# A change to a kernel

A Trainium2 kernel in raw Bass. Each change is traced through the code before it is run; then its result is given, and at the end why.

## The inputs

From the reference program:

~~~python
D_MODEL = 1024
BATCH = 1
SEQ = 256
DEPTH = 1
D_MIX = D_MODEL
GLA_HEADS = 4
GLA_DV = (D_MIX // 2) // GLA_HEADS
GLA_DK = GLA_DV // 2
GLA_LOWRANK = 16
GLA_TAU = 16.0
GLA_CHUNK = 16
ATT_HEADS = 8
ATT_HD = (D_MIX - GLA_HEADS * GLA_DV) // ATT_HEADS
DILATIONS = ((128, 1), (512, 4), (2048, 16))
ATT_BLOCK = 128
N_GROUPS = 4
EXPERTS_PER_GROUP = 8
N_EXPERTS = N_GROUPS * EXPERTS_PER_GROUP
TOP_K = 2
D_FF_EXPERT = 512
MOE_BLOCK = 128
EPS = 1e-6
GLA_QK = GLA_HEADS * GLA_DK
GLA_V = GLA_HEADS * GLA_DV
ATT_W = ATT_HEADS * ATT_HD
IN_SIZES = (GLA_QK, GLA_QK, GLA_V, GLA_V, GLA_LOWRANK, ATT_W, ATT_W, ATT_W)
IN_SPLITS = tuple(sum(IN_SIZES[:i + 1]) for i in range(len(IN_SIZES) - 1))
IN_COLS = sum(IN_SIZES)
CTX_LEN = 256
GRID_W = 64
CHUNK = 64
HG_DK = 128
HG_HEADS = D_MODEL // HG_DK
HG_DV = D_MODEL // HG_HEADS
HG_FDIM = HG_HEADS * HG_DK
HG_VDIM = HG_HEADS * HG_DV
ML_HEADS = 4
ML_DV = D_MODEL // ML_HEADS
ML_DK = ML_DV // 2
ML_QKDIM = ML_HEADS * ML_DK
def setup_inputs(seed=0):
    out = dict(first_inputs(seed))
    for name, value in second_inputs(seed + 1).items():
        if name != "x":
            out[name + "_2"] = value
    return out
def setup_inputs(seed=0):
    import zlib
    import numpy as np
    out = dict(_drawn_inputs(seed))
    spreads = {}
    factors = {'router_group_b': 6.566,
     'router_expert_b': 3.429,
     'ctx_2': 2.771,
     'b_ada_2': 2.693,
     'norm1_g_2': 8.0,
     'norm2_g_2': 11.787,
     'hg_lb_logits_2': 6.852,
     'hg_norm_g_2': 8.0,
     'ml_conv_b_2': 64.0,
     'ml_norm_g_2': 44.694,
     'b_group_2': 20.003,
     'b_router_2': 46.504,
     'final_norm_g_2': 7.995,
     'ml_conv_w_2': 6.702}
    for name, (base, spread) in spreads.items():
        noise = np.random.default_rng([zlib.crc32(name.encode()), seed]).standard_normal(out[name].shape)
        drawn = base * np.exp(spread * noise) if base else spread * noise
        out[name] = jnp.asarray(drawn.astype(out[name].dtype))
    for name, factor in factors.items():
        out[name] = (out[name] * factor).astype(out[name].dtype)
    return out
~~~

## The kernel

This version passes the check below. Parts that the changes do not touch are left out, as marked.

~~~python
from contextlib import ExitStack, contextmanager
import concourse.bass as bass
from concourse import mybir
ALU = mybir.AluOpType
ACT = mybir.ActivationFunctionType
AX_X = mybir.AxisListType.X
F32 = mybir.dt.float32
I32 = mybir.dt.int32
U8 = mybir.dt.uint8
P = 128
D = 1024
T = 256
TT = T // P
KD = D // P
EPS = 1e-6
BANK = 512
LEVELS = (1, 2, 4, 8, 16, 32, 64)
GH, GDK, GDV, GLR = 4, 64, 128, 16
AH, AHD = 8, 64
HH, HDK, HDV = 8, 128, 128
# ... lines 21 to 24 left out
FF = 512
# ... lines 26 to 30 left out
        self.sem, self.n = sem, 0
# ... lines 32 to 38 left out
def phase(nc, tag):
    sems = []
    with ExitStack() as st:
        def sb(name, shape, dt=F32):
            return st.enter_context(nc.sbuf_tensor(tag + name, shape, dt))
        def sem(name):
            sems.append(nc.alloc_semaphore(tag + name))
            return sems[-1]
# ... lines 47 to 49 left out
def setup(nc, stack):
    c = Core()
    c.nc = nc
    def sb(name, shape, dt=F32):
        return stack.enter_context(nc.sbuf_tensor(name, shape, dt))
    c.ring = sb("weight_ring", [P, 6, KD * FF])
    c.h = sb("residual", [P, TT, D])
    c.ident = sb("ident", [P, P])
    c.ones = sb("ones", [P, P])
# ... lines 59 to 61 left out
    c.modc = sb("modulation_columns", [P, 2, 2 * KD])
# ... lines 63 to 68 left out
    c.egain, c.eshift = (sb("expert_" + x, [P, 2, KD]) for x in ("gain", "shift"))
    c.ps = stack.enter_context(nc.psum_tensor("ps", [P, 8, BANK], F32))
    c.vch = Chain(stack.enter_context(nc.semaphore("vector_steps")))
    c.ach = Chain(stack.enter_context(nc.semaphore("scalar_steps")))
    c.pch = Chain(stack.enter_context(nc.semaphore("pool_steps")))
    def arrivals(tag, n):
        return [stack.enter_context(nc.semaphore(f"{tag}{i}")) for i in range(n)]
    c.s_e1, c.s_e2 = arrivals("experts_1_in", 7), arrivals("experts_2_in", 10)
    c.s_m2 = arrivals("mixer_2_in", 4)
    c.s_small = stack.enter_context(nc.semaphore("small_in"))
    c.s_gain = stack.enter_context(nc.semaphore("expert_gain_in"))
# ... lines 80 to 82 left out
    c.S = c.states[:, 0:2 * D].rearrange("p (d n) -> p d n", d=2)
# ... lines 84 to 89 left out
def both_ways(eng, dst, src, sem):
    nonc = dict(allow_slow_non_contiguous=True)
    eng.dma_start(dst[:, 0, :], by_col(src), **nonc).then_inc(sem, 16)
    eng.dma_start(dst[:, 1, :], src.rearrange("o (p k) -> p (o k)", k=KD), **nonc).then_inc(sem, 16)
# ... lines 94 to 112 left out
def piece(c, slot, n=FF, k=KD):
    return c.ring[:, slot, 0:k * n].rearrange("p (k n) -> p k n", k=k)
def load_one(c, sp, sems, u, which, W, e=None, third=None):
    e = bass.ds(u, 1) if e is None else e
    slot = 3 * u + which
# ... lines 118 to 121 left out
    dst = c.ring[:, slot, :] if u < 2 else third[:, which, :]
    sp.dma_start(dst.rearrange("p (o n) -> p o n", o=1), src).then_inc(sems[slot], 16)
def load_cols(c, sp, sems, slot, w, a):
    sp.dma_start(piece(c, slot), w[0, :, a:a + 512].rearrange("(k p) n -> p k n", p=P)).then_inc(sems[slot], 16)
# ... lines 126 to 128 left out
def mixer1(c, t, mod):
# ... lines 130 to 136 stand in the diff
        gcol = sb("gcol", [P, KD])
# ... lines 138 to 154 left out
        AT = sb("AT", [P, GH, 4, P])
        cnt = sb("cnt", [P, TT, T])
        add = sb("add", [P, TT, T])
# ... lines 158 to 163 left out
        catG, catA = nT[:, 0:4], nT[:, 4:8]
        mc = sb("mod_c", [P, KD, 2])
        mcs = sb("mod_silu", [P, KD, 64])
        mpart = sb("mod_part", [P, BANK])
# ... lines 168 to 176 stand in the diff
        Mf = M[:].rearrange("p x c n -> p (x c n)")
        dist, part = Mf[:, 0:T].bitcast(I32), Mf[:, T:2 * T].bitcast(I32)
        junk = Dl[:].rearrange("p x c n -> p (x c n)")
        s_x, s_gain, s_lrw, s_gn = [sem(f"x_in{i}") for i in range(TT)], sem("gain_in"), sem("lowrank_in"), sem("gla_gain_in")
        s_w = [sem(f"w_in{i}") for i in range(6)]
# ... lines 182 to 191 left out
        s_PT, s_PTe, s_pv, s_pvtk = (sem(x) for x in ("PT_done", "PT_ready", "pv_done", "pv_taken"))
# ... lines 193 to 199 stand in the diff
               [("N", 4, 0), ("N", 4, 1), ("N", 5, 0), ("N", 5, 1)]
        NJ = len(jobs)
# ... lines 202 to 208 stand in the diff
            slots.append(slots[read_order[x - 6]])
        for s_, x in zip((3, 4, 0, 1, 2, 5), [WO, WO + 1] + read_order[NX - 6:]):
            label[slots[x]] = s_
        slots = [label[s_] for s_ in slots]
        nth = [slots[:x].count(slots[x]) + 1 for x in range(NX)]
        def has_come(x):
            return s_w[slots[x]], 16 * nth[x]
        def read(x):
            return (s_proj, done_with[x]) if x < 6 else (s_mpart, x - ADA + 1)
        block = st.enter_context(nc.Block())
        @block.sync
        def _(sp):
# ... lines 221 to 223 left out
            def load(x, w, a):
                if x >= 6:
                    sp.wait_ge(*read(read_order[x - 6]))
                sp.dma_start(piece(c, slots[x]), w[0, :, a:a + 512].rearrange("(k p) n -> p k n", p=P)).then_inc(s_w[slots[x]], 16)
# ... lines 228 to 241 left out
        def _(pool):
# ... lines 243 to 247 left out
            pool.dma_start(mc[:, :, 0], t["c_2"].rearrange("o (k p) -> p (o k)", p=P), allow_slow_non_contiguous=True).then_inc(s_mc, 16)
            pool.dma_start(mc[:, :, 1], t["c_ctx_2"].rearrange("(k p) -> p k", p=P), allow_slow_non_contiguous=True).then_inc(s_mc, 16)
            pool.iota(col, [[1, P]], base=0, channel_multiplier=0).then_inc(s_iota, 1)
            pool.iota(row, [[0, P]], base=0, channel_multiplier=1).then_inc(s_iota, 1)
            pool.memset(c.ones[:], 1.0).then_inc(s_iota, 1)
            pool.wait_ge(s_stat, 1)
            pool.wait_ge(s_zero, 1)
            pool.tensor_tensor(stat[:, 1, 0:TT], stat[:, 0, 0:TT], c.neg_half[:, 0:TT], ALU.pow).then_inc(s_rstd, 1)
# ... lines 256 to 262 stand in the diff
            both_ways(pool, c.egain, t["norm2_g"], c.s_gain)
# ... lines 264 to 267 left out
        def _(pe):
            pe.wait_ge(s_ident, 1)
            pe.wait_ge(s_n, 2)
            for b in range(4):
                for q in range(4):
                    k, tt = 2 * b + q // 2, q % 2
                    last = pe.transpose(ps[:, b, q * P:(q + 1) * P], n[:, tt, k * P:(k + 1) * P], c.ident[:])
                last.then_inc(s_tr, 1)
            def project(j, ks=range(KD)):
                kind, x, i = jobs[j]
                bank = 4 + j % 2
                if j >= 2 and ks[0] == 0:
                    pe.wait_ge(s_evac, j - 1)
                if kind in "TN" and i == 0:
                    pe.wait_ge(*has_come(x))
                w = piece(c, slots[x]) if kind in "TN" else None
                if kind == "z":
                    pe.wait_ge(s_evac, LR)
                    pe.wait_ge(s_lrw, 96)
                    last = pe.matmul(ps[:, bank, 0:T], w_gate[:, i * P:(i + 1) * P], lrT[:], start=True, stop=True)
                else:
                    if kind == "lr":
                        pe.wait_ge(s_lrw, 96)
                    for k in ks:
# ... lines 292 to 294 left out
                        if kind == "T":
                            last = pe.matmul(ps[:, bank, 0:T], w[:, k, i * P:(i + 1) * P], nT[:, k, :], start=first, stop=end)
                        elif kind == "N":
                            last = pe.matmul(ps[:, bank, :], nT[:, k, i * P:(i + 1) * P], w[:, k, :], start=first, stop=end)
                        else:
                            j4 = k % 4
                            last = pe.matmul(ps[32 * j4:32 * j4 + 32, bank, 0:T], w_lr[:, k, :], nT[:, k, :], start=(k < 4), stop=(k >= 4))
                if kind == "z" or ks[-1] == KD - 1:
                    last.then_inc(s_proj, 1)
            def scores(it, heads, bank):
                w = (it + 1) * P
                for a in heads:
                    r = slice((a % 2) * 64, (a % 2) * 64 + 64)
                    q = (a - heads[0]) // 2
                    last = pe.matmul(ps[:, bank + a % 2, q * w:(q + 1) * w], aqT[r, a // 2, it * P:(it + 1) * P],
                                     akT[r, a // 2, 0:w], start=True, stop=True)
                last.then_inc(s_S, 1)
            def p_transposes(g):
# ... lines 313 to 318 left out
                for q in range(4):
                    last = pe.transpose(ps[:, g % 4, q * P:(q + 1) * P], src[:, half * 4 + q, jt * P:(jt + 1) * P], c.ident[:])
                last.then_inc(s_PT, 1)
            def weighted_values():
                pe.wait_ge(s_PTe, len(PT_GROUPS))
                pe.wait_ge(s_evac, NJ)
                for hh in range(4):
                    for it in range(TT):
                        for jt in range(it + 1):
                            for par in range(2):
# ... lines 329 to 331 left out
                                last = pe.matmul(ps[par * 64:par * 64 + 64, 4 + hh // 2, at:at + P], av[:, jt, a * AHD:(a + 1) * AHD], p,
                                                 start=(jt == 0), stop=(jt == it))
                    if hh % 2:
                        last.then_inc(s_pv, 1)
            def level(l):
# ... lines 337 to 343 left out
                for hh in range(2):
                    for tile in range(TT if l < NLV else 1):
                        for par in range(2):
# ... lines 347 to 355 left out
                            last = pe.matmul(o, a, b, start=True, stop=True)
                last.then_inc(s_A, 1)
            def mod_piece(i):
                pe.wait_ge(*has_come(ADA + i))
# ... lines 360 to 366 stand in the diff
                    j = k % 4
                    last = pe.matmul(ps[32 * j:32 * j + 32, 7, :], mcs[:, k, 32 - 2 * i:64 - 2 * i], w[:, k, :],
                                     start=(i == 0 and k < 4), stop=(i == NP_ - 1 and k >= 4), skip_group_check=True)
                last.then_inc(s_mpart, 1)
            def mod_total():
                pe.wait_ge(s_mptk, 1)
                for q in range(4):
# ... lines 374 to 381 stand in the diff
            pe.wait_ge(s_evac, 8)
# ... lines 383 to 388 left out
            mod_piece(0)
            for j in range(11, 16):
                project(j)
            mod_piece(1)
# ... lines 393 to 395 left out
            mod_piece(2)
            project(17)
            level(0)
            mod_piece(3)
# ... lines 400 to 425 stand in the diff
                    for jt in range(i2 + 1):
# ... lines 427 to 445 stand in the diff
                    last = pe.transpose(ps[:, 2 + tt, k * P:(k + 1) * P], n[:, tt, k * P:(k + 1) * P], c.ident[:])
                last.then_inc(s_ctr, 1)
            for tt in range(TT):
                pe.wait_ge(s_cT, tt + 1)
                for half in range(2):
                    merge(tt, half, range(4)).then_inc(s_mix, 1)
        @block.scalar
        def _(act):
            link = lambda ins: c.ach(act, ins)
            nonc = dict(allow_slow_non_contiguous=True)
            act.dma_start(gcol[:], t["norm1_g"].rearrange("o (k p) -> p (o k)", p=P), **nonc).then_inc(s_gain, 16)
# ... lines 457 to 464 left out
            act.activation(n[:, 1, :], h[:, 1, :], ACT.Copy, scale=stat[:, 1, 1:2]).then_inc(s_n, 1)
            act.wait_ge(s_gain, 16)
# ... lines 467 to 471 left out
            def take(j):
                kind, x, i = jobs[j]
                bank = 4 + j % 2
# ... lines 475 to 499 left out
            act.activation(mcs[:, :, 32:34], mc[:], ACT.Silu).then_inc(s_mcs, 1)
# ... lines 501 to 512 left out
            for g, (it, jt, half) in enumerate(PT_GROUPS):
# ... lines 514 to 516 left out
                act.activation(dst, ps[:, g % 4, :].rearrange("p (a n) -> p a n", a=4), ACT.Copy).then_inc(s_PTe, 1)
# ... lines 518 to 524 stand in the diff
            level(5)
            take(20)
            level(6)
            for b in range(2):
                act.wait_ge(s_pv, b + 1)
# ... lines 530 to 549 stand in the diff
            dve.memset(w_lr[:], 0.0).then_inc(s_lrz, 1)
# ... lines 551 to 563 left out
            dve.wait_ge(s_gain, 16)
# ... lines 565 to 682 left out
def context(c, t, sb, sem, nT, sq, wide):
    ps = c.ps
# ... lines 685 to 698 left out
    nth, used = {}, {6: 0, 7: 0}
# ... lines 700 to 710 left out
    half = sb("ctx_w", [P, 2, KD * 256])
# ... lines 712 to 738 left out
    s_w, s_row = [sem(f"ctx_w_in{i}") for i in range(2)], [sem(f"ctx_row_in{i}") for i in range(2)]
# ... lines 740 to 772 left out
        for tt in range(TT):
# ... lines 774 to 778 left out
        for tt in range(TT):
# ... lines 780 to 932 left out
        link = lambda ins: c.vch(dve, ins)
# ... lines 934 to 936 left out
        link = lambda ins: c.vch(dve, ins)
# ... lines 938 to 1016 left out
def moe(c, t, w, last):
    nc, ps, h = c.nc, c.ps, c.h
    with phase(nc, w["tag"]) as (st, sb, sem):
# ... lines 1020 to 1023 left out
        mod, ready = w.get("mod"), w.get("ready")
# ... lines 1025 to 1030 left out
        if ready:
            nT, sq = third[:, 1, 0:KD * T].rearrange("p (k n) -> p k n", k=KD), third[:, 0, 0:D]
        else:
            nT = sb("nT", [P, KD, T])
# ... lines 1035 to 1062 left out
        slot = sb("slot", [P, 2, TT])
# ... lines 1064 to 1096 left out
        s_table, s_pad, s_part, s_ptk = sem("block_table"), sem("router_padded"), sem("logit_parts"), sem("parts_taken")
# ... lines 1098 to 1416 left out
        def _(dve):
# ... lines 1418 to 1617 left out
            for tt in range(TT):
                dst = n[:, tt, :]
# ... lines 1620 to 1629 stand in the diff
        NLV = len(LEVELS) + 1
# ... lines 1631 to 1634 left out
        S, C, mctx, lb, oml = c.S, c.C, c.mctx, c.lb, c.oml
        by_k = lambda v: v.rearrange("p (k n) -> p k n", k=KD)
        nT, nTp = by_k(c.three[:, 2, 0:KD * T]), by_k(c.three[:, 2, KD * T:])
        yaT, Vb = by_k(c.three[:, 1, 0:KD * T]), c.three[:, 1, KD * T:]
        Qb = c.three[:, 0, :]
        qT = yaT
        FT = sb("FT", [P, 4128 + 2048])
        misc = sb("misc", [P, 1536])
# ... lines 1643 to 1647 left out
        AT = s5.rearrange("p (a q n) -> p a q n", a=HH, q=4)
# ... lines 1649 to 1660 left out
        LI, LF, az, MM = (FT[0:MH, 4128 + 512 * i:4128 + 512 * i + 512].rearrange("p (d n) -> p d n", d=2) for i in range(4))
        raw = FT[0:16, 4128 + 1536:4128 + 1536 + T]
# ... lines 1663 to 1666 left out
        gate_m = Qb[:, 0:2 * D].rearrange("p (t n) -> p t n", t=TT)
        y_m = Qb[:, 2 * D:4 * D].rearrange("p (t n) -> p t n", t=TT)
# ... lines 1669 to 1674 stand in the diff
        yT = FT[:, 0:2048].rearrange("p (a n) -> p a n", a=KD)
        tmp = FT[:, 2080:2592].rearrange("p (b n) -> p b n", b=2)
        g1, hx = FT[:, 2592:3616], FT[:, 3616:4128]
        RW = 2 * NE
        hT, spare = nT, nTp[:].rearrange("p k n -> p (k n)")
# ... lines 1680 to 1686 left out
        nbT = sb("nbT", [P, 3, HH])
# ... lines 1688 to 1692 left out
        cols = s5[:, 3872:3920].rearrange("p (q t d a) -> p q t d a", q=3, t=TT, d=2)
# ... lines 1694 to 1699 stand in the diff
        s_lbd, s_q, s_qtk, s_p, s_ptk, s_e, s_f, s_kd = (sem(a) for a in (
# ... lines 1701 to 1711 left out
        s_rw, s_rpad, s_shw, s_shp, s_rb, s_rwg = (sem("router_" + a) for a in ("in", "padded", "shift_wide", "shift_done", "bias_in", "scaled"))
# ... lines 1713 to 1718 left out
        def queries_of(l, x, tile):
            L = 2 ** (l - 1)
            at = Qm[:, 0, x, tile * P:(tile + 1) * P]
            runs = [[2 * L, P // (2 * L)], [HH * T + L, 2], [1, L]]
            return bass.AP(at.tensor, at.offset, [list(at.ap[0])] + [r_ for r_ in runs if r_[1] > 1])
        munits = [(d, a) for a in range(MH) for d in range(2)]
        FILL = (3, 3, 3, 3, 3, 3, 3, 3)
# ... lines 1726 to 1736 stand in the diff
                return s_p, 4 * (p - 2) + 4
            if p < 10:
                return s_t, 2 * (p - 6) + 2
            if p < 12:
                return s_x, 4 * (p - 10) + 4
            if p < 16:
                return s_v, 2 * (p - 12) + 2
            if p < 22:
                return s_fl, 4 * (p - 16) + 4
            return s_B, 4 * (p - 22) + 4
# ... lines 1747 to 1754 stand in the diff
            load_one(c, sp, c.s_e2, 2, 0, W, third=c.three)
# ... lines 1756 to 1768 left out
        def _(pool):
            link = lambda ins: c.pch(pool, ins)
            b = t["b_in_2"]
            def bias_row(q):
                a = M2_PIECES[(6, 7, 8, 9, 12, 13, 14, 15)[q]][1]
                pool.dma_start(bv[:, q % 2, :], row_view(b, a, a + 512)).then_inc(s_bv[q % 2], 16)
            pool.tensor_scalar(mcol[:, 1, :], c.modc[:, 0, KD:2 * KD], 1.0, None, ALU.add).then_inc(s_gm, 1)
# ... lines 1776 to 1781 stand in the diff
            link(pool.memset(tri[:], 1.0))
# ... lines 1783 to 1787 left out
            pool.wait_ge(s_nTd, 4)
# ... lines 1789 to 1795 stand in the diff
            pool.wait_ge(s_iM, 4)
# ... lines 1797 to 1802 left out
            pool.tensor_tensor(stat[:, 1, :], stat[:, 0, :], c.neg_half[:], ALU.pow).then_inc(s_yr, 1)
# ... lines 1804 to 1810 stand in the diff
                bias_row(q)
# ... lines 1812 to 1818 left out
            pool.tensor_tensor(halves, c.ident[:, 0:RW], c.ident[:, RW:P], ALU.add).then_inc(s_rpad, 1)
            pool.wait_ge(c.s_gain, 3 * GAIN)
# ... lines 1821 to 1826 stand in the diff
            pool.tensor_tensor(c.egain[:], c.egain[:], escale, ALU.mult).then_inc(s_eg, 1)
# ... lines 1828 to 1838 left out
        def _(pe):
# ... lines 1840 to 1853 left out
            def forget(j):
                w = arrived(pe, 2 + j // 4) if j % 4 == 0 else piece(c, slot_of(2 + j // 4))
                if j < 4:
                    pe.wait_ge(s_qtk, j + 1)
                else:
                    pe.wait_ge(s_ptk, j - 3)
                for k in range(KD):
                    mm = pe.matmul(ps[:, 4 + j % 4, 0:T], w[:, k, (j % 4) * P:(j % 4 + 1) * P], nT[:, k, :], start=(k == 0), stop=(k == KD - 1))
                mm.then_inc(s_p, 1)
# ... lines 1863 to 1870 stand in the diff
                    mm = pe.matmul(ps[:, 6 + j % 2, :], nT[:, k, tile * P:(tile + 1) * P], w[:, k, :], start=(k == 0), stop=(k == KD - 1))
                mm.then_inc(s_t, 1)
            def unit(m):
# ... lines 1874 to 1876 left out
                else:
                    pe.wait_ge(s_M, 2 * (l - 1) + hg + 1)
                    if l < NLV:
                        pe.wait_ge(s_km, 12 + 4 * hg if l == 1 else 2 * HH + 2 * (l - 2) + hg + 1)
                if m >= 3:
                    pe.wait_ge(s_Atk, m - 2)
                for q in range(4):
                    x = hg * 4 + q
                    for tile in range(TT):
# ... lines 1886 to 1889 left out
                        elif l < NLV:
                            a, b = (K1 if l == 1 else Km)[:, x, this], queries_of(l, x, tile)
                        else:
# ... lines 1893 to 1902 stand in the diff
                if 0 < s_ < NU // 2 - 1:
                    tokens(s_)
            def qk(j):
                w = arrived(pe, 10 + j // 4) if j % 4 == 0 else piece(c, slot_of(10 + j // 4))
# ... lines 1907 to 1939 left out
            def values(j):
                i, tile = 12 + j // 2, j % 2
                w = arrived(pe, i) if tile == 0 else piece(c, slot_of(i))
                if j >= 4:
                    pe.wait_ge(s_vtk, j - 3)
                elif j == 1:
                    pe.wait_ge(s_xtk, 8)
                for k in range(KD):
                    mm = pe.matmul(ps[:, j % 4, :], nTp[:, k, tile * P:(tile + 1) * P], w[:, k, :], start=(k == 0), stop=(k == KD - 1))
                mm.then_inc(s_v, 1)
# ... lines 1950 to 1957 left out
            for j in range(2, 6):
                values(j)
            pe.wait_ge(s_ex, 3)
            pe.wait_ge(s_ya, 4)
            for q, src in enumerate((LI, az, LF)):
                for tile in range(TT):
                    for d in range(2):
# ... lines 1965 to 1970 stand in the diff
                if a:
# ... lines 1972 to 1980 left out
            def filler(f):
                i, j = divmod(f, 4)
                w = arrived(pe, 16 + i) if j == 0 else piece(c, slot_of(16 + i))
                if f >= 2:
                    pe.wait_ge(s_flt, f - 1)
                rhs = nT if i < 4 else yaT
# ... lines 1987 to 1989 left out
            pe.wait_ge(s_qk, 1)
# ... lines 1991 to 1996 stand in the diff
                if m + 1 < len(munits):
# ... lines 1998 to 2080 left out
        def _(act):
            act.activation(n[:, 1, :], h[:, 1, :], ACT.Copy, scale=c.hsq[:, 1:2]).then_inc(s_n1, 1)
            act.wait_ge(s_gm, 2)
            for b in (0, 2):
                act.wait_ge(s_tr, b + 1)
                for k in (2 * b, 2 * b + 1):
                    act.activation(nT[:, k, :], ps[:, b, (k % 2) * T:(k % 2 + 1) * T], ACT.Identity,
                                   scale=mcol[:, 0, k:k + 1], bias=c.modc[:, 0, k:k + 1]).then_inc(s_nTa, 1)
            act.wait_ge(s_n, 1)
            act.wait_ge(s_r1, 1)
# ... lines 2091 to 2096 stand in the diff
                act.activation(K1[:, a, d::2], K[:, d, a, d::2], ACT.Copy).then_inc(s_km, 1)
            for j in range(8):
                act.wait_ge(s_q, j + 1)
                act.activation(qT[:, j, :], ps[:, (j + 4) % 8, 0:T], ACT.Silu, bias=bT[:, 0, j:j + 1]).then_inc(s_qtk, 1)
            for j in range(2 * HH):
                d, a = divmod(j, HH)
# ... lines 2103 to 2105 left out
                act.activation(K[:, d, a, :], z, ACT.Sigmoid, scale=-1.0, bias=nbT[:, 1 + d, a:a + 1]).then_inc(s_ptk, 1)
                if j >= 2:
# ... lines 2108 to 2113 stand in the diff
                    act.wait_ge(s_kr, 2 * (l - 2) + hg + 1)
                    hs = slice(hg * 4, hg * 4 + 4)
                    halves = lambda v: v.rearrange("p c (b s e) -> p (c b) s e", s=2, e=2 ** (l - 1))
                    for d in range(2):
                        ins = act.activation(halves(Km[:, hs, :])[:, :, d, :], halves(K[:, d, hs, :])[:, :, d, :], ACT.Copy)
# ... lines 2119 to 2121 left out
            act.activation(gate, gate_in, ACT.Silu).then_inc(s_silu, 1)
# ... lines 2123 to 2131 left out
            act.activation(LI, ps[0:MH, 0, :].rearrange("p (d n) -> p d n", d=2), ACT.Copy).then_inc(s_rows, 1)
            act.activation(LF, ps[0:MH, 4, :].rearrange("p (d n) -> p d n", d=2), ACT.Copy).then_inc(s_rows, 1)
# ... lines 2134 to 2144 left out
            for b in range(4):
                act.wait_ge(s_ytr, b + 1)
# ... lines 2147 to 2152 stand in the diff
                d, a = munits[m]
# ... lines 2154 to 2167 left out
            for m, (d, a) in enumerate(munits):
                for tile in range(TT):
# ... lines 2170 to 2173 left out
                    act.activation(r[:, e % 2, :], ps[:, 5 + 2 * (e % 2), 0:VW], ACT.Copy, scale=cols[:, 1, tile, d, a:a + 1]).then_inc(s_r, 1)
# ... lines 2175 to 2182 left out
            for b in (0, 2):
                act.wait_ge(s_ymt, b + 1)
                for x in range(2):
                    act.activation(ybT[:, 2 * b + x, :].rearrange("p (r q) -> p q r", r=ROWS),
                                   ps[:, 4 + b, x * T:(x + 1) * T].rearrange("p (q r) -> p q r", r=ROWS), ACT.Copy).then_inc(s_yb, 1)
# ... lines 2188 to 2195 left out
            for g in range(3):
                half, tile = divmod(g, 2)
                act.wait_ge(s_hT, g + 1)
                act.activation(hT[:, 4 * half:4 * half + 4, tile * P:(tile + 1) * P], ps[:, g, :].rearrange("p (k n) -> p k n", k=4),
                               ACT.Copy).then_inc(s_hca, 1)
# ... lines 2201 to 2203 left out
        def _(dve):
# ... lines 2205 to 2213 left out
            def forget(j):
                d, a = divmod(j, HH)
                dve.wait_ge(s_e, j + 1)
                dve.wait_ge(s_ptk, j + 1)
# ... lines 2218 to 2266 left out
            def tokens(j):
# ... lines 2268 to 2274 left out
                if tile == 1:
                    dve.wait_ge(s_ttk, j + 1)
                    dve.tensor_copy(mark[:], c.ones[:, 0:1]).then_inc(s_bvu, 1)
            def gather_A(m):
                l, hg = hunits[m]
                dve.wait_ge(s_A, m + 1)
                for tile in range(TT):
                    src = ps[:, 2 * (m % 3) + tile, :].rearrange("p (a n) -> p a n", a=4)
                    mask = c.mask_d[:] if l == DIAG else c.mask_x[:, min(l, NLV - 1) - 1, :]
                    if l == NLV:
                        ins = dve.tensor_copy(AT[:, heads(hg), 1 + tile, :], src)
# ... lines 2286 to 2299 stand in the diff
            scale(2)
# ... lines 2301 to 2334 left out
            one = c.ones[0:MH, 0:1].to_broadcast([MH, T])
# ... lines 2336 to 2340 left out
            for d in range(2):
                u = rev(LI[:, d, :], d)
# ... lines 2343 to 2348 stand in the diff
                    yv = y[:, tile, hg * 512:hg * 512 + 512]
# ... lines 2350 to 2366 left out
            def values(j):
                q, tile = j // 2, j % 2
                if tile == 0:
                    dve.wait_ge(s_bv[q % 2], 16 * (2 + q // 2) + 16)
                dve.wait_ge(s_v, j + 1)
                if j < 4:
                    dst = Vm[:, tile, 2 * q:2 * q + 2, 0:MDV]
                    dve.tensor_tensor(dst, ps[:, j % 4, :].rearrange("p (a n) -> p a n", a=2),
                                      bv[:, q % 2, :].rearrange("p (a n) -> p a n", a=2), ALU.add).then_inc(s_vtk, 1)
                else:
                    dst = gate_m[:, tile, (q - 2) * 512:(q - 2) * 512 + 512]
                    dve.tensor_tensor(dst, ps[:, j % 4, :], bv[:, q % 2, :], ALU.add).then_inc(s_vtk, 1)
                if tile == 1 and q < 2:
# ... lines 2380 to 2391 stand in the diff
            dve.wait_ge(s_ctk, 1)
            values(6)
            values(7)
# ... lines 2395 to 2454 left out
            dve.wait_ge(s_flt, NF)
            link(dve.tensor_tensor(A[:, 0:4], A[:, 0:4], pre[:, 0, 0:4], ALU.mult))
            link(dve.tensor_tensor(A[:, 4:8], A[:, 4:8], pre[:, 0, 4:8], ALU.mult))
            dve.wait_ge(s_sg, 2)
            dve.wait_ge(s_num, 2 * len(munits))
            for j in range(8):
                dve.wait_ge(s_B, j + 1)
                link(dve.tensor_tensor(tmp[:, j % 2, :], pre[:, 1, j, :], ps[:, j % 4, 0:T], ALU.mult))
# ... lines 2463 to 2487 left out
def two_blocks(nc, t, mod):
    with ExitStack() as stack:
        c = setup(nc, stack)
        mixer1(c, t, mod)
        with ExitStack() as st:
# ... lines 2493 to 2495 left out
            c.three = st.enter_context(nc.sbuf_tensor("expert_set_2", [P, 3, KD * FF], F32))
            mixer2(c, t, mod)
            moe(c, t, dict(EXPERTS_2, sets=3, gains=3 * GAIN, mod=mod[0:1, :], sems=c.s_e2, late=(), ready=1), True)
# ... lines 2499 to 2504 left out
def kernel(**inputs):
# ... lines 2506 to 2516 left out
    mod = nc.dram_tensor("modulation_rows", (2, 6 * 1024), _mybir.dt.from_np(_np.dtype("float32"))).ap()
# ... lines 2518 to 2520 left out
~~~

## The check

Each version is built for the chip and then run in the instruction-level simulator with its race detector on. The run must end, and the outputs must be finite and agree with the reference within bounds. A version can fail by a data race, a semaphore race, a deadlock, NaN or inf, wrong values, a read of memory that it has not written, or a refusal by the build. The simulator fills memory that was never written with NaN and refuses most reads of bytes that still belong to an earlier tile.

## Change 1, to the kernel above

~~~diff
--- before.py
+++ after.py
@@ -130,7 +130,7 @@
     nc, ps, h = c.nc, c.ps, c.h
     with phase(nc, "m1_") as (st, sb, sem):
         NLV = len(LEVELS) + 1
-        NP_ = 6 * D // BANK
+        NP_ = 2 * D // BANK
         n = sb("n", [P, TT, D])
         nT = sb("nT", [P, KD, T])
         sq = sb("sq", [P, D])
@@ -168,9 +168,7 @@
         pick = sb("mod_pick", [P, 32])
         brow = sb("mod_bias_rows", [2 * KD, P])
         each = sb("mod_each", [2 * KD, 4, 4, 2])
-        brow2 = sb("mod_later_bias", [KD, BANK])
         mask_f = sb("mask_f", [P, 7, P], U8)
-        mrow = sb("mod_rows", [KD, BANK])
         flat = lambda x: x[:].rearrange("p a n -> p (a n)")
         col, row, xor = (flat(az)[:, i * P:(i + 1) * P].bitcast(I32) for i in range(3))
         gt, high = (flat(zT)[:, i * P:(i + 1) * P].bitcast(I32) for i in range(2))
@@ -193,7 +191,6 @@
         s_cat, s_ctr, s_cT, s_mix = (sem(x) for x in ("cat_ready", "cat_transposed", "catT_ready", "mix_done"))
         s_mc, s_mz, s_mcs, s_pick, s_mb = (sem("mod_" + x) for x in ("c_in", "zeroed", "silu", "pick", "bias_in"))
         s_mpart, s_mptk, s_msum, s_modc = (sem("mod_" + x) for x in ("part", "part_taken", "sum", "cols"))
-        s_mout = sem("mod_out")
         w_cols = [1552, 2064, 0, 1024, 512, 2576]
         jobs = [("T", 0, i) for i in range(4)] + [("T", 1, i) for i in range(4)] + [("T", 2, i) for i in range(4)] + \
                [("lr", None, 0), ("N", 3, 0), ("z", None, 0), ("z", None, 1), ("N", 3, 1)] + \
@@ -202,7 +199,7 @@
         LR, Z1 = 13, 16
         done_with = [max(j + 1 for j, job in enumerate(jobs) if job[1] == x) for x in range(6)]
         ADA, WO, NX = 6, 6 + NP_, 8 + NP_
-        read_order = [0, 1, ADA, 2, ADA + 1, 3, ADA + 2, ADA + 3, 4, ADA + 4, ADA + 5, 5] + [ADA + i for i in range(6, NP_)]
+        read_order = [0, 1, ADA, 2, ADA + 1, 3, ADA + 2, ADA + 3, 4, 5]
         label = {}
         slots = list(range(6))
         for x in range(6, NX):
@@ -256,7 +253,6 @@
             for tt in range(TT):
                 pool.iota((dist, part)[tt], [[-1, T]], base=tt * P, channel_multiplier=1).then_inc(s_dist, 1)
             pool.dma_start(brow[:], t["b_ada_2"][:, 0:2 * D].rearrange("o (k p) -> (o k) p", p=P)).then_inc(s_mb, 16)
-            pool.dma_start(brow2[:], t["b_ada_2"][:, 2 * D:6 * D].rearrange("o (i n) -> (o i) n", n=BANK)).then_inc(s_mb, 16)
             pool.dma_start(gn[:], row_view(t["gla_norm_g"], 0, GDV)).then_inc(s_gn, 16)
             pool.memset(AT[:], 0.0).then_inc(s_AT0, 1)
             pool.wait_ge(s_proj, 9)
@@ -360,7 +356,7 @@
                 if i == 0:
                     pe.wait_ge(s_mcs, 1)
                     pe.wait_ge(s_pick, 1)
-                    pe.wait_ge(s_mb, 32)
+                    pe.wait_ge(s_mb, 16)
                     pe.matmul(ps[:, 6, 0:4 * KD], brow[:], each[:].rearrange("k q i r -> k (q i r)"), start=True, stop=False, skip_group_check=True)
                 w = piece(c, slots[ADA + i])
                 for k in range(KD):
@@ -374,8 +370,11 @@
                     last = pe.matmul(ps[:, 6, q * KD:(q + 1) * KD], mpart[:, q * P:(q + 1) * P], pick[:, 0:KD],
                                      start=False, stop=(q == 3), skip_group_check=True)
                 last.then_inc(s_msum, 1)
-                pe.matmul(ps[0:KD, 7, :], pick[:, KD:3 * KD:2], mpart[:], start=True, stop=False)
-                pe.matmul(ps[0:KD, 7, :], c.ident[0:KD, 0:KD], brow2[:], start=False, stop=True).then_inc(s_msum, 1)
+            def merge(tt, half, ks):
+                for k in ks:
+                    last = pe.matmul(ps[:, 4 + 2 * half + tt, :], nT[:, k, tt * P:(tt + 1) * P], piece(c, slots[WO + half])[:, k, :],
+                                     start=(k == 4), stop=(k == 3))
+                return last
             early, late = range(0, 4), range(4, KD)
             for j in range(9):
                 project(j)
@@ -400,26 +399,26 @@
             project(18, early)
             level(1)
             project(18, late)
-            mod_piece(4)
             level(2)
+            mod_total()
             project(19)
             level(3)
-            mod_piece(5)
             project(20, early)
             level(4)
             project(20, late)
-            mod_piece(6)
             level(5)
             weighted_values()
-            mod_piece(7)
             level(6)
-            mod_piece(8)
-            mod_piece(9)
+            for half in range(2):
+                pe.wait_ge(*has_come(WO + half))
+            pe.wait_ge(s_pvtk, 2)
+            merge(0, 0, range(4, 8))
             level(7)
-            mod_piece(10)
-            mod_piece(11)
+            merge(1, 0, range(4, 8))
             level(8)
-            mod_total()
+            pe.wait_ge(s_modc, 1)
+            merge(0, 1, range(4, 8))
+            merge(1, 1, range(4, 8))
             pe.wait_ge(s_Atk, NLV + 1)
             for i2 in range(TT):
                 for hd in range(GH):
@@ -427,19 +426,6 @@
                         last = pe.matmul(ps[:, i2, hd * P:(hd + 1) * P], AT[:, hd, jt * 2 + i2, :],
                                          gv[:, jt, hd * P:(hd + 1) * P], start=(jt == 0), stop=(jt == i2))
                 last.then_inc(s_og, 1)
-            def merge(tt, half, ks):
-                for k in ks:
-                    last = pe.matmul(ps[:, 4 + 2 * half + tt, :], nT[:, k, tt * P:(tt + 1) * P], piece(c, slots[WO + half])[:, k, :],
-                                     start=(k == 4), stop=(k == 3))
-                return last
-            for half in range(2):
-                pe.wait_ge(*has_come(WO + half))
-            pe.wait_ge(s_pvtk, 2)
-            merge(0, 0, range(4, 8))
-            merge(1, 0, range(4, 8))
-            pe.wait_ge(s_modc, 2)
-            merge(0, 1, range(4, 8))
-            merge(1, 1, range(4, 8))
             for tt in range(TT):
                 pe.wait_ge(s_cat, tt + 1)
                 for k in range(4):
@@ -518,7 +504,14 @@
             take(17)
             level(1)
             level(2)
+            act.wait_ge(s_mpart, NP_)
+            act.activation(mpart[:], ps[:, 7, :], ACT.Copy).then_inc(s_mptk, 1)
             take(18)
+            act.wait_ge(s_msum, 1)
+            for r in range(2):
+                ins = act.activation(c.modc[:, r, :].rearrange("p (i q) -> p q i", q=4),
+                                     ps[:, 6, 0:4 * KD].rearrange("p (q i r) -> p q i r", q=4, r=2)[:, :, :, r], ACT.Copy)
+            ins.then_inc(s_modc, 1)
             level(3)
             take(19)
             level(4)
@@ -530,20 +523,9 @@
                 act.activation(catA[:, 2 * b:2 * b + 2, :].rearrange("p k n -> p (k n)"), ps[:, 4 + b, :], ACT.Copy).then_inc(s_pvtk, 1)
             level(7)
             level(8)
-            act.wait_ge(s_mpart, NP_)
-            act.activation(mpart[:], ps[:, 7, :], ACT.Copy).then_inc(s_mptk, 1)
-            act.wait_ge(s_msum, 2)
-            for r in range(2):
-                ins = act.activation(c.modc[:, r, :].rearrange("p (i q) -> p q i", q=4),
-                                     ps[:, 6, 0:4 * KD].rearrange("p (q i r) -> p q i r", q=4, r=2)[:, :, :, r], ACT.Copy)
-            ins.then_inc(s_modc, 1)
-            act.activation(mrow[:], ps[0:KD, 7, :], ACT.Copy).then_inc(s_modc, 1)
-            act.wait_ge(s_modc, 2)
-            act.dma_start(mod[0:1, 2 * D:6 * D].rearrange("o (i n) -> (o i) n", n=BANK), mrow[:]).then_inc(s_mout, 16)
             for tt in range(TT):
                 act.wait_ge(s_ctr, tt + 1)
                 act.activation(catG[:, :, tt * P:(tt + 1) * P], ps[:, 2 + tt, :].rearrange("p (k n) -> p k n", k=4), ACT.Copy).then_inc(s_cT, 1)
-            act.wait_ge(s_mout, 16)
         @block.vector
         def _(dve):
             link = lambda ins: c.vch(dve, ins)
@@ -1620,10 +1602,18 @@
                 dve.scalar_tensor_tensor(by_m(dst), acc(tt, 0, 4), stat[:, 1, tt:tt + 1], by_m(frow[:]), ALU.mult, ALU.mult).then_inc(s_end, 1)
 def m2_load(c, sp, t, p):
     name, a = M2_PIECES[p]
-    load_cols(c, sp, c.s_m2, p % 4, t[name], a)
+    load_cols(c, sp, c.s_m2, M2_AT[p] % 4, t[name], a)
 M2_PIECES = [("w_in_2", a) for a in (O_HQ, O_HQ + 512, O_HF, O_HF + 512, O_HF + 1024, O_HF + 1536, O_HV, O_HV + 512, O_HG, O_HG + 512,
                                      O_MQ, O_MQ + 512, O_MV, O_MV + 512, O_MG, O_MG + 512, O_P11, O_P12, O_P11 + 512, O_P12 + 512)] + \
-            [(w, a) for w in ("w_branch_a_2", "w_branch_b_2", "w_out_2") for a in (0, 512)]
+            [(w, a) for w in ("w_branch_a_2", "w_branch_b_2", "w_out_2") for a in (0, 512)] + \
+            [("w_ada_2", a) for a in (3 * D, 3 * D + 512, 4 * D, 4 * D + 512, 2 * D, 2 * D + 512, 5 * D, 5 * D + 512)]
+ADA2 = 26
+M2_SLOTS = ((0, ADA2, ADA2 + 2, ADA2 + 3, ADA2 + 4, ADA2 + 5, ADA2 + 6, ADA2 + 7, 24), (1, ADA2 + 1, 6, 9, 12, 15, 18, 21, 25),
+            (2, 4, 7, 10, 13, 16, 19, 22), (3, 5, 8, 11, 14, 17, 20, 23))
+M2_AT = {p: 4 * turn + slot for slot, ps in enumerate(M2_SLOTS) for turn, p in enumerate(ps)}
+M2_BEFORE = {p: ps[turn] for ps in M2_SLOTS for turn, p in enumerate(ps[1:])}
+M2_ISSUE = (ADA2, ADA2 + 1, ADA2 + 2, 4, ADA2 + 3, 5, 6, 7, ADA2 + 4, 8, 9, 10, 11, 12, 13, 14, ADA2 + 5, 15, ADA2 + 6, 16, ADA2 + 7, 17,
+            18, 24, 19, 20, 21, 22, 23, 25)
 def mixer2(c, t, mod):
     nc, ps, h = c.nc, c.ps, c.h
     with phase(nc, "m2_") as (st, sb, sem):
@@ -1669,6 +1659,10 @@
         sel = misc[0:MH, D:D + 512].rearrange("p (a n) -> p a n", a=MH)
         grow_m = misc[:, 0:D]
         den = sb("den_", [P, 1])
+        cvec, csilu = c.modc[:, 1, 0:KD], c.modc[:, 1, KD:2 * KD]
+        ada_sum = [AT[:, 2 * i:2 * i + 2, 1:3, :].rearrange("p a q n -> p a (q n)") for i in range(4)] + \
+                  [y_m[:, i // 2, (i % 2) * 512:(i % 2) * 512 + 512].rearrange("p (a n) -> p a n", a=2) for i in range(4)]
+        ada_rows = (misc[:, D:D + 512], FT[:, 0:512])
         pre = s4.rearrange("p (x a n) -> p x a n", x=2, a=KD)
         A = S[:].rearrange("p d n -> p (d n)").rearrange("p (a n) -> p a n", a=KD)
         ybT = Vb.rearrange("p (a n) -> p a n", a=KD)
@@ -1694,6 +1688,8 @@
         s_w = c.s_m2
         s_bv, s_bvu, s_hrow, s_grow, s_g1 = [sem(f"bv_in{i}") for i in range(2)], sem("bv_used"), sem("hrow_in"), sem("grow_in"), sem("g1_in")
         s_es, s_eg = sem("expert_scale_in"), sem("expert_gain")
+        s_ada, s_cin, s_cs, s_az2, s_ab, s_as, s_atk, s_arow = (sem("ada_" + a) for a in (
+            "summed", "c_in", "silu", "zeroed", "bias_in", "total", "total_taken", "rows_out"))
         s_r1 = sem("first_root")
         s_gm, s_n, s_n1, s_hsc, s_tr, s_nTa, s_nTd, s_nTp = (sem(a) for a in (
             "gain", "normed0", "normed1", "h_scaled", "n_tr", "nT_even", "nT_odd", "nT_permuted"))
@@ -1726,11 +1722,13 @@
         first_fill = [sum(FILL[:i]) for i in range(9)]
         NF = 24
         def slot_of(p):
-            return p % 4
+            return M2_AT[p] % 4
         def arrived(pe, p):
-            pe.wait_ge(s_w[slot_of(p)], 16 * (p // 4) + 16)
+            pe.wait_ge(s_w[slot_of(p)], 16 * (M2_AT[p] // 4) + 16)
             return piece(c, slot_of(p))
         def used(p):
+            if p >= ADA2:
+                return s_ada, p - ADA2 + 1
             if p < 2:
                 return s_q, 4 * p + 4
             if p < 6:
@@ -1747,8 +1745,8 @@
         block = st.enter_context(nc.Block())
         @block.sync
         def _(sp):
-            for p in range(4, len(M2_PIECES)):
-                sp.wait_ge(*used(p - 4))
+            for p in M2_ISSUE:
+                sp.wait_ge(*used(M2_BEFORE[p]))
                 m2_load(c, sp, t, p)
             W = [t[x] for x in ("w_gate_2", "w_up_2", "w_down_2")]
             sp.wait_ge(s_ymt, 4)
@@ -1776,6 +1774,11 @@
             pool.wait_ge(s_gm, 1)
             pool.tensor_tensor(mcol[:, 0, :], mcol[:, 0, :], mcol[:, 1, :], ALU.mult).then_inc(s_gm, 1)
             pool.tensor_tensor(c.rowb[:, 0:TT], c.rowb[:, 0:TT], c.neg_half[:, 0:TT], ALU.pow).then_inc(s_r1, 1)
+            pool.dma_start(cvec, t["c_2"].rearrange("o (k p) -> p (o k)", p=P), allow_slow_non_contiguous=True).then_inc(s_cin, 16)
+            pool.memset(AT[:, :, 1:3, :], 0.0).then_inc(s_az2, 1)
+            pool.wait_ge(s_az2, 1)
+            pool.dma_start(AT[0:1, :, 1:3, :].rearrange("p a q n -> p a (q n)"),
+                           t["b_ada_2"][:, 3 * D:5 * D].rearrange("o (a n) -> o a n", a=HH)).then_inc(s_ab, 16)
             pool.dma_start(hrow, row_view(t["hg_norm_g_2"], 0, D)).then_inc(s_hrow, 16)
             bias_row(0)
             bias_row(1)
@@ -1789,7 +1792,6 @@
             pool.tensor_copy(nTp[:].rearrange("p k (q r) -> p k q r", r=ROWS),
                              nT[:].rearrange("p k (r q) -> p k q r", r=ROWS)).then_inc(s_nTp, 1)
             both_ways(pool, c.egain, t["norm2_g_2"], c.s_gain)
-            both_ways(pool, c.eshift, mod[0:1, 3 * D:4 * D], c.s_gain)
             for q in range(2, 4):
                 pool.wait_ge(s_bvu, q - 1)
                 bias_row(q)
@@ -1804,7 +1806,13 @@
             pool.wait_ge(s_y, 2)
             pool.dma_start(grow_m, row_view(t["ml_norm_g_2"], 0, D)).then_inc(s_grow, 16)
             pool.wait_ge(s_o, 4)
+            pool.memset(Qb[:, 2 * D:4 * D], 0.0).then_inc(s_az2, 1)
+            pool.wait_ge(s_az2, 2)
+            for i, a in enumerate((2 * D, 5 * D)):
+                pool.dma_start(y_m[0:1, i, :], t["b_ada_2"][:, a:a + D]).then_inc(s_ab, 16)
             pool.memset(Vm[:, :, :, MDV:VW], 1.0).then_inc(s_tri, 1)
+            pool.wait_ge(s_arow, 16)
+            both_ways(pool, c.eshift, mod[0:1, 3 * D:4 * D], c.s_gain)
             both_ways(pool, escale, mod[0:1, 4 * D:5 * D], s_es)
             for q in range(6, 8):
                 pool.wait_ge(s_bvu, q - 1)
@@ -1821,6 +1829,7 @@
             pool.tensor_copy(shw, c.eshift[:, 0, :][:, :, None].to_broadcast([P, KD, P])).then_inc(s_shw, 1)
             pool.wait_ge(s_yms, 1)
             pool.tensor_tensor(mstat[:, 1, :], mstat[:, 0, :], c.neg_half[:, 0:8], ALU.pow).then_inc(s_ymr, 1)
+            pool.wait_ge(s_arow, 48)
             pool.dma_start(g1, row_view(mod, 2 * D, 3 * D)).then_inc(s_g1, 16)
             pool.wait_ge(s_es, GAIN)
             link(pool.tensor_scalar(escale, escale, 1.0, None, ALU.add))
@@ -1863,8 +1872,10 @@
             def tokens(j):
                 i, tile = 6 + j // 2, j % 2
                 w = arrived(pe, i) if tile == 0 else piece(c, slot_of(i))
-                if j < 2:
-                    pe.wait_ge(s_ptk, 15 + j)
+                if j == 0:
+                    pe.wait_ge(s_ptk, 15)
+                elif j == 1:
+                    pe.wait_ge(s_atk, 1)
                 else:
                     pe.wait_ge(s_ttk, j - 1)
                 for k in range(KD):
@@ -1893,10 +1904,18 @@
                             a, b = K[:, tile, x, this], Q[tile][:, x, other]
                         mm = pe.matmul(o, a, b, start=True, stop=True)
                 mm.then_inc(s_A, 1)
+            def ada_total(b, bank):
+                pe.wait_ge(s_ada, 4 * b + 4)
+                for i in range(4):
+                    mm = pe.matmul(ps[32 * i:32 * i + 32, bank, :].rearrange("p (a n) -> p a n", a=2), c.ones[:, 0:32], ada_sum[4 * b + i],
+                                   start=True, stop=True)
+                mm.then_inc(s_as, 1)
             for j in range(2 * HH):
                 forget(j)
             pe.wait_ge(s_qtk, 8)
             tokens(0)
+            pe.wait_ge(s_ptk, 16)
+            ada_total(0, 7)
             for s_ in range(NU // 2):
                 unit(2 * s_)
                 unit(2 * s_ + 1)
@@ -1965,6 +1984,7 @@
                         at = ((q * TT + tile) * 2 + d) * MH
                         mm = pe.matmul(ps[:, 4, at:at + MH], src[:, d, tile * P:(tile + 1) * P], c.ident[0:MH, 0:MH], start=True, stop=True)
             mm.then_inc(s_cols, 1)
+            ada_total(1, 5)
             values(6)
             values(7)
             def keys_queries(a):
@@ -1991,6 +2011,7 @@
             pe.wait_ge(s_vtk, 8)
             pe.wait_ge(s_ctk, 1)
             pe.wait_ge(s_tri, 3)
+            pe.wait_ge(s_atk, 2)
             keys_queries(0)
             max_row(0)
             for m, (d, a) in enumerate(munits):
@@ -2091,6 +2112,12 @@
             for tt in range(TT):
                 act.activation(h[:, tt, :], h[:, tt, :], ACT.Copy, scale=c.rowb[:, tt:tt + 1]).then_inc(s_hsc, 1)
             act.wait_ge(s_lbd, 1)
+            act.wait_ge(s_cin, 16)
+            act.activation(csilu, cvec, ACT.Silu).then_inc(s_cs, 1)
+            def take_ada(b, bank):
+                act.wait_ge(s_as, b + 1)
+                act.activation(ada_rows[b], ps[:, bank, :], ACT.Copy).then_inc(s_atk, 1)
+                act.wait_ge(s_atk, b + 1)
             def first_keys(j):
                 d, a = divmod(j, HH)
                 act.wait_ge(s_f, 2 * j + 2)
@@ -2108,6 +2135,8 @@
                     first_keys(j - 2)
             first_keys(2 * HH - 2)
             first_keys(2 * HH - 1)
+            take_ada(0, 7)
+            act.dma_start(mod[0:1, 3 * D:5 * D].rearrange("o (i n) -> (o i) n", n=512), ada_rows[0][0:P:32, :]).then_inc(s_arow, 16)
             act.wait_ge(s_A, 4)
             for l in range(2, NLV):
                 for hg in range(2):
@@ -2147,6 +2176,10 @@
                 act.activation(yaT[:, 2 * b:2 * b + 2, :].rearrange("p k n -> p (k n)"), ps[:, 4 + b, :], ACT.Copy).then_inc(s_ya, 1)
             act.wait_ge(s_cv, 8)
             act.activation(QK, QK, ACT.Silu).then_inc(s_qk, 1)
+            take_ada(1, 5)
+            for i, a in enumerate((2 * D, 5 * D)):
+                act.dma_start(mod[0:1, a:a + D].rearrange("o (i n) -> (o i) n", n=512),
+                              ada_rows[1][64 * i:64 * i + 64:32, :]).then_inc(s_arow, 16)
             act.wait_ge(s_vtk, 8)
             act.activation(gate_m, gate_m, ACT.Sigmoid).then_inc(s_gate, 1)
             def exps(m):
@@ -2286,14 +2319,33 @@
                     else:
                         ins = dve.copy_predicated(AT[:, heads(hg), 3 * tile, :], mask[:, None, :].to_broadcast([P, 4, P]), src)
                 ins.then_inc(s_Atk, 1)
+            def ada(i, ks=range(KD)):
+                w = arrived(dve, ADA2 + i)
+                if ks[0] == 0:
+                    dve.wait_ge(s_cs, 1)
+                    dve.wait_ge(s_ab, 16 if i < 4 else 48)
+                for k in ks:
+                    ins = dve.scalar_tensor_tensor(ada_sum[i], w[:, k, :].rearrange("p (a n) -> p a n", a=2), csilu[:, k:k + 1], ada_sum[i],
+                                                   ALU.mult, ALU.add)
+                    if k < KD - 1:
+                        link(ins)
+                if ks[-1] == KD - 1:
+                    ins.then_inc(s_ada, 1)
+            ADA_AT = {1: (1, range(0, 3)), 2: (1, range(3, 6)), 3: (1, range(6, 8)), 4: (2, range(0, 3)), 5: (2, range(3, 6)), 6: (2, range(6, 8)),
+                      9: (3, range(0, 3)), 10: (3, range(3, 6)), 11: (3, range(6, 8))}
+            ada(0)
             for j in range(HH):
                 forget(j)
+                if j in ADA_AT:
+                    ada(*ADA_AT[j])
             dve.wait_ge(s_qtk, 8)
             dve.wait_ge(s_f, 2 * HH)
             dve.wait_ge(s_tr, 4)
             first(0)
             for j in range(HH, 2 * HH):
                 forget(j)
+                if j in ADA_AT:
+                    ada(*ADA_AT[j])
             dve.wait_ge(s_f, 4 * HH)
             first(1)
             gather_A(0)
@@ -2343,6 +2395,7 @@
                 link(dve.tensor_tensor_scan(rev(MM[:, d, :], d), u, u, mctx[:, d, :], ALU.max, ALU.max))
             link(dve.tensor_tensor(LF, MM, LF, ALU.add))
             dve.tensor_scalar(LF, LF, -1.0, 80.0, ALU.mult, ALU.min).then_inc(s_max, 1)
+            dve.wait_ge(s_arow, 16)
             for hg in range(2):
                 for tile in range(TT):
                     dve.wait_ge(s_o, 2 * hg + tile + 1)
@@ -2380,12 +2433,18 @@
                     dve.wait_ge(s_vtk, j + 1)
                     dve.tensor_copy(mark[:], c.ones[:, 0:1]).then_inc(s_bvu, 1)
             dve.wait_ge(s_o, 4)
+            ada(4)
             values(0)
+            ada(5)
             values(1)
             for j in range(4, 8):
                 conv(j)
-            for j in range(2, 6):
-                values(j)
+            values(2)
+            ada(6)
+            values(3)
+            values(4)
+            ada(7)
+            values(5)
             dve.wait_ge(s_cols, 1)
             link(dve.tensor_copy(s5[:, 3872:3920], ps[:, 4, 0:48]))
             dve.tensor_scalar(cols[:, 1], cols[:, 1], SC, None, ALU.mult).then_inc(s_ctk, 1)
~~~

### Trace

1. Diff in order.
- mixer1: `NP_` 12 to 4, `brow2`, `mrow` and `s_mout` removed, `read_order` shortened, `s_mb` wait 16. `mod_total` moves after level 2 and the first-half merges move between levels 6 and 8 (banks 4 to 7). Act takes `mpart` and `c.modc` earlier.
- mixer2: eight `w_ada_2` pieces and the tables `M2_AT`, `M2_BEFORE`, `M2_ISSUE`. Accumulators lie in `AT` and `y_m`, rows in `misc` and `FT`, `cvec`/`csilu` in `c.modc[:, 1]`. Eight semaphores are new. Pool seeds the accumulators with bias, DVE accumulates, PE totals into banks 7 and 5, and Act copies and stores to `mod`.

2. mixer1 slots. ADA=6, WO=10, NX=12. `read_order` is 0,1,6,2,7,3,8,9,4,5. x=6..11 inherit slots 0,1,0,2,1,3. The label pairs are 10→3, 11→4, 8→0, 9→1, 4→2, 5→5, over old slots 1,3,0,2,4,5. All are distinct, so the labelling is a permutation. WO waits for `s_mpart` 2 and WO+1 for piece 3's projection; both come before PE reaches level 6.

3. Modulation columns. Pieces 0..3 fill rows 2i, 2i+1 of each quadrant of bank 7; `pick[:, 0:KD]` takes eight rows, four pieces times two. stop falls at i=3. How `pick` and `each` are filled is left out.

4. Can Act and PE lock? Act waits `s_mpart` 4 after level(2); PE runs mod_piece(3) before project(18). Act copies `mpart`, takes 18, then waits `s_msum` 1. PE has project(18), levels 1 and 2, then mod_total, which needs only `s_mptk`. project(19) needs evac 18 and project(20) evac 19, both done by take(18). No cycle.

5. Do the early merges clash? merge(0,0) and merge(1,0) write banks 4 and 5 after `s_pvtk` 2, with catA complete. merge(0,1) writes bank 6 and merge(1,1) bank 7 after `s_modc` 1; the bank 7 reader precedes that increment on Act. The start flag is at k=4, and the stop at k=3 in the second half. The bank addresses of `level` are left out. Act reaches the pv copies after its level(6), which PE has already run, so `s_pvtk` arrives. The removed `s_mout` wait guarded the removed `mrow` DMA.

6. Piece tables. Slots hold 9+9+8+8=34 pieces, which is 26+8. `M2_ISSUE` has 30 entries. Slot 0 issues 26,28,29,30,31,32,33,24; slot 1 27,6,9,12,15,18,21,25; slot 2 4,7,...,22; slot 3 5,8,...,23. Each matches `M2_SLOTS`, so turn and semaphore value agree. Pieces 0..3 keep slots 0..3, so the prefetch is unchanged, and the last occupants stay 24,25,22,23.

7. SP queue, first half. 26 waits s_q 4, 27 s_q 8, 28 s_ada 1, 4 s_p 4, 29 s_ada 3, 5 s_p 8, 6 s_ada 2, 7 s_p 12, 30 s_ada 4. Does DVE reach ada(2) without piece 5? It ends at forget(6), fed by pieces 2 and 3. ada(3) ends at j=11, fed by piece 4. The chain advances.

8. SP queue, second half. 31 waits s_ada 5 after piece 14's s_x 8; 15 waits s_v 2; 32 s_ada 6; 16 s_v 4; 33 s_ada 7; 17 s_v 6; 18 s_v 8; 24 s_ada 8. DVE does ada4, values0, ada5, values1, convs, values2, ada6, values3, values4, ada7, values5. 33 needs s_v 4, and PE values(3) has no vtk wait; values(4) needs vtk 1, values(5) vtk 2. PE `ada_total(1)` needs ada 8, which follows. values(6) then needs piece 15, already issued. No cycle.

9. Accumulation. The bias sits on partition 0 over zeros: `s_az2` orders memset before DMA, `s_ab` 16 or 48 before DVE. `link` covers k<7, assuming Chain waits, and `s_ada` ends each piece. Pieces 3D..5D map to `AT` pairs, 2D and 5D to `y_m` halves. The ones matmul sums partitions; M=32 outputs start at 0,32,64,96, separate quadrants. Rows 0:P:32 give four 512-wide rows in order; 64i..64i+64 by 32 gives two each.

10. Banks 7 and 5. `ada_total(0, 7)` follows `s_ptk` 16, covering forget(15), and tokens(1) waits `s_atk` 1. Total 1 into bank 5 follows `s_ya` 4; keys_queries follows `s_atk` 2. Act reaches take_ada(0) after first_keys(15), which is after its own 16th ptk.

11. `AT[:, :, 1:3]` is replaced whole at l==NLV by tensor_copy of both tiles, after PE's later `s_A`; matmuls complete in order. `y_m` is cleared after `s_o` 4. What `s5` held before the pool memset is left out.

12. `misc[:, D:D+512]` is guarded on DVE by `s_arow` 16 before the y loop. `FT[:, 0:512]`: the DMAs read it until `s_arow` 48, and `yT` covers those bytes. Who writes `yT`, and after what wait? The printed wait for 48 is pool's, ahead of the `g1` load and after `s_ymr`. The `yT` writer is left out, so the WAR neither closes nor fails here.

13. DRAM `mod`: eshift and escale follow `s_arow` 16, covering 3D..5D; `g1` follows 48, and the final phase reads 5D onward after that. `s_arow` can hold only 16 at the first wait unless both later DMAs have begun; either way the first is complete, since they are issued after ada(7). To check that: DVE passed its `s_arow` 16 wait before ada(4), so the first store landed earlier. Order holds.

14. Is `c.modc[:, 1]` still needed? Printed mixer2 code reads row 0 only, and the context code belongs to an earlier phase. Its call is left out.

15. Weighing: queue orders, counts, banks and DRAM waits close on printed lines. The riskiest new access is the `FT[:, 0:512]` store against later `yT`, with only pool's `pool.wait_ge(s_arow, 48)` shown. No certain fault is met; a pass is expected, with a data race as the alternative.

Verdict before the run: it passes the check (chance of passing: 64 in 100).

### Result

The version failed with a data race.

~~~text
RaceCondition: Single-core race (core 0)
WRITE(m2_FT) without proper synchronization with prior op READ(m2_FT) that updates m2_ada_rows_out to 32, but this WRITE only waited on m2_ada_rows_out >= 16 since its last clear or decrement (3 increments before that are not counted). The prior op is SDMA packets on HWDGE queue of Activation (qActDynamicHW) engines 0,1 (#8 on engine 0).
Prior Instruction I-7816 : ACT DMACopy wait:S[m2_ada_total_taken]>=2 out=[dt.float32@modulation_rows_set+2048:[[512, 2], [1, 512]]] in=[dt.float32@m2_FT_set:[[197632, 2], [1, 512]]] queue=qActDynamicHW mode=Copy oob_is_err=True cce_op=AluOpType.bypass single_packet=False ant_dge_precooked=False  update:S[m2_ada_rows_out]+=16
Current Instruction I-8875 : DVE TensorTensor wait:S[vector_steps]>=403 out=[dt.float32@m2_FT_set:[[6176, 128], [1, 256]]] in=[dt.float32@m2_FT_set+2080:[[6176, 128], [1, 256]], dt.float32@ctx_states_set:[[4104, 128], [1, 256]]] op=AluOpType.add  update:S[m2_mg_yT]++1
~~~

## Trying a fix

The WRITE is DVE instruction I-8875, an add into `FT` columns 0 to 255, the first block of `yT`; the READ is I-7816, the Act DMA that stores half of `ada_rows[1]`, `FT[:, 0:512]`, to `mod` and brings `s_arow` to 32. Act issues two such stores after `take_ada(1, 5)`, so all three stores end at 48. The only printed DVE wait on `s_arow` asks for 16, which covers the first store from `misc`; pool's wait for 48 does not hold DVE back. Placing `ada_rows[1]` in `FT` set this off, the overlap that step 12 left open. DVE needs 48 before `yT` is written: a wait before the `s_B` loop covers both stores and, likely, every `yT` block.

~~~diff
--- before.py
+++ after.py
@@ -2517,4 +2517,5 @@
             dve.wait_ge(s_sg, 2)
             dve.wait_ge(s_num, 2 * len(munits))
+            dve.wait_ge(s_arow, 48)
             for j in range(8):
                 dve.wait_ge(s_B, j + 1)
~~~

At 48 all three row stores have ended, so both reads of `FT[:, 0:512]` precede the adds. Act issues the stores before the gate sigmoid and the per-unit exponentials, and they need nothing from this later DVE loop, so no cycle arises. No memory or semaphore is added and no count moves. What remains is a fault hidden behind this one in the left-out tail of mixer2 or in the second expert phase; the earlier accesses have already run. Chance of passing: 83 in 100.

The patched version passed the check.

The run confirms that `dve.wait_ge(s_arow, 48)` ahead of the loop closes the reported race and that no other fault shows in the check; the patched version was not run on a chip. The patch cures the fault and keeps the whole change. It also holds the first product into `tmp`, outside the borrowed columns; a wait between that product and the first `yT` add would do too. "Likely, every `yT` block" guesses at the left-out adds.

## Why change 1 failed

The deciding rule is in the Trainium skill's DMA page: only the full semaphore increment tells that a transfer is complete, and that an engine has issued it and gone on does not. Before the change no printed line stores from these columns; mixer1 sent the rows from `mrow` and waited on `s_mout`.

On a chip an overwritten source row would put wrong values in `mod`. The hazard is real, though much work lies between store and write, so a hit is likely rare (not run).

The trace in hindsight. Step 12 reached the exact pair and asked "Who writes `yT`, and after what wait?", then left it because the writer is not printed. `s_arow` is a name this change creates, so every direct wait on it stands in the diff, and none for 48 is on DVE. A left-out DVE wait on something that pool raises after its own wait for 48, such as `s_g1`, could still have ordered the write; the message shows that none does. The printed DVE lines just before and at the head of the loop wait on `s_flt`, `s_sg`, `s_num`, `s_B` and, through `link`, on `vector_steps`, none of which the row stores increment; Act's issue of the store may precede them, but its completion need not.

Step 15 then called this the riskiest access while naming only a wait on another engine, and still forecast a pass. Step 13 also claimed that the final phase reads 5D onward after the 48 wait; the printed code shows `mixer2` called before `moe`, but that read is not printed. So step 15's "banks and DRAM waits close on printed lines" is too wide; step 5 had also noted that the bank addresses of `level` are left out. In step 13 one later store begun, not both, is enough to lift `s_arow` past 16; its conclusion about the first store stands. Step 1 puts the early merges into banks 4 to 7 between levels 6 and 8, but the two into banks 6 and 7 follow level 8. The slot and queue counts of steps 6 to 8 recount correctly.

To carry over. When a change borrows part of a buffer as a DMA source, list every view over those bytes and require the next compute write to be ordered after that DMA's completion, here after its full count, by its own wait or through an engine that has waited for it. For a semaphore the change creates, the complete diff shows every direct wait; unprinted old lines can order the writer only indirectly, for example through something raised after such a wait.
